# A change to a kernel

A Trainium2 kernel in raw Bass. Each change is traced through the code before it is run; then its result is given, and at the end why.

## The inputs

From the reference program:

~~~python
D_MODEL = 1024
BATCH = 1
SEQ = 256
DEPTH = 1
PLE_DIM = 256
HEAD_DIM = 64
FOX_HEADS = 8
RWKV_HEADS = 8
FOX_WIDTH = FOX_HEADS * HEAD_DIM
RWKV_WIDTH = RWKV_HEADS * HEAD_DIM
MIX_WIDTH = FOX_WIDTH + RWKV_WIDTH
Q_BLOCK = 128
DECAY_LORA = 64
ICLR_LORA = 64
GATE_LORA = 128
FOX_IN = 4 * FOX_WIDTH + FOX_HEADS
RWKV_IN = 3 * RWKV_WIDTH + DECAY_LORA + ICLR_LORA + GATE_LORA
IN_WIDTH = FOX_IN + RWKV_IN
FOX_SPLIT_IDX = (FOX_WIDTH, 2 * FOX_WIDTH, 3 * FOX_WIDTH, 4 * FOX_WIDTH)
RWKV_SPLIT_IDX = (RWKV_WIDTH, 2 * RWKV_WIDTH, 3 * RWKV_WIDTH,
                  3 * RWKV_WIDTH + DECAY_LORA, 3 * RWKV_WIDTH + DECAY_LORA + ICLR_LORA)
N_EXPERTS = 32
TOP_K = 4
EXPERT_FF = 1024
SWIGLU_LIMIT = 7.0
SWIGLU_ALPHA = 1.702
MOE_BLOCK = 256
NORM_EPS = 1e-6
GN_EPS = 64e-5
kernel_name = "fox_rwkv7_hybrid_moe_ple_block"
~~~

The reference program's inputs, by name, type and shape:

~~~text
x: float32 [1, 256, 1024]
p: float32 [1, 1, 256, 256]
mix_norm: float32 [1, 1024]
w_in: float32 [1, 1024, 3848]
fox_f_bias: float32 [1, 8]
fox_q_norm: float32 [1, 64]
fox_k_norm: float32 [1, 64]
rwkv_mu: float32 [1, 1792]
rwkv_w0: float32 [1, 512]
rwkv_w2: float32 [1, 64, 512]
rwkv_a0: float32 [1, 512]
rwkv_a2: float32 [1, 64, 512]
rwkv_g2: float32 [1, 128, 512]
rwkv_k_k: float32 [1, 512]
rwkv_k_a: float32 [1, 512]
rwkv_r_k: float32 [1, 8, 64]
rwkv_ln_w: float32 [1, 512]
rwkv_ln_b: float32 [1, 512]
w_out: float32 [1, 1024, 1024]
moe_norm: float32 [1, 1024]
w_router: float32 [1, 1024, 32]
b_router: float32 [1, 32]
w_gu: float32 [1, 32, 1024, 2048]
b_gu: float32 [1, 32, 2048]
w_down: float32 [1, 32, 1024, 1024]
b_down: float32 [1, 32, 1024]
ple_norm: float32 [1, 1024]
w_ple_gate: float32 [1, 1024, 1024]
w_ple_proj: float32 [1, 256, 1024]
final_norm: float32 [1024]
~~~

## The kernel

This version passes the check below. Parts that the changes do not touch are left out, as marked.

~~~python
from contextlib import ExitStack
import concourse.bass as bass
from concourse import mybir
F32 = mybir.dt.float32
F16 = mybir.dt.float16
I32 = mybir.dt.int32
ALU = mybir.AluOpType
ACT = mybir.ActivationFunctionType
AX = mybir.AxisListType
P = 128
D = 1024
SEQ = 256
TB = SEQ // P
KD = D // P
# ... lines 15 to 20 left out
NE = 32
TOPK = 4
# ... lines 23 to 29 left out
SLOTS = 64
NCH = SEQ // SLOTS
NITEM = NE + SEQ * TOPK // SLOTS
IW = NITEM + 1
NSLOT = 6
PW = 512
FAR = 1000.0
PLACE = (8, 9, 0, 1, 2, 10, 3, 6, 11, 7, 4, 5, 12, 13, 14)
NEXTRA = 3
PAD = -3.0e38
FOXW, RW0 = NHEAD * HD, 4 * NHEAD * HD + NHEAD
ZP = [(RW0 + 3 * FOXW, 256), (RW0 + FOXW, PW), (RW0, PW), (RW0 + 2 * FOXW, PW),
      (0, PW), (FOXW, PW), (3 * FOXW, PW), (2 * FOXW, PW)]
Z_PIECE = [0] * 2 + [1] * 4 + [2] * 4 + [3] * 4 + [4] * 4 + [5] * 4 + [6] * 4
NZ = len(Z_PIECE)
# ... lines 45 to 52 left out
CONST, NCONST = layout([("ident", P), ("blk", P), ("inclT", CH), ("strictT", CH), ("m0", CH)]
                       + [(f"m{k}T", CH) for k in range(6)]
                       + [("eye", CH), ("causal", 3 * P), ("reset", SEQ), ("tri", P), ("ones", SEQ),
                          ("iota_s", 2 * SLOTS), ("delta", NHEAD), ("iota_i", IW), ("thr", 1), ("eval", P),
# ... lines 57 to 77 left out
PE_STEPS += ["mean", "var", "xo00", "xo01", "T00", "xo10", "T01", "xo11", "T10", "lg0", "T11", "lg1", "pp0", "rank", "pp2",
             "rrT", "grT", "count", "pos", "ri", "gi", "ei"]
# ... lines 80 to 93 left out
    elif kind in ("t", "tt"):
# ... lines 95 to 107 left out
    elif kind in ("x", "y"):
        mixa += [f"{kind}{n}"]
DVE_STEPS = (["init", "hn0", "hn1"] + [f"hT{k}" for k in range(0, KD, 2)]
             + [f"sh{n}" for n in range(6)] + ["ksq", "scan"] + [f"sh{n}" for n in range(6, 10)] + ["kmax", "kk", "bprod"]
             + [f"sh{n}" for n in range(10, 14)] + ["tildes"]
             + mixv + ["wr", "cent", "vsq", "mix", "xo00", "xo01", "half0", "T00", "xo10", "half1", "T01", "xo11",
                       "sel0", "sel1", "rt", "top", "gr", "rr", "rrT", "valid", "oh", "tabs"])
# ... lines 115 to 118 left out
def fox_rwkv7_moe_ple(nc, t, out):
    with ExitStack() as ctx:
        def sb(name, shape, dt=F32):
            return ctx.enter_context(nc.sbuf_tensor(name, shape, dt))
        def sem(name):
            return ctx.enter_context(nc.semaphore(name))
        PS = ctx.enter_context(nc.psum_tensor("PS", [P, 8, 512], F32))
        PSF = PS[:, :, :].rearrange("p b n -> p (b n)")
        ring = sb("ring", [P, NSLOT, KD * PW])
        con = sb("con", [P, NCONST])
        prm = sb("prm", [P, NPARAM])
        xq = sb("xq", [P, TB * D])
        hT = sb("hT", [P, KD, SEQ])
        B = sb("B", [P, 15, D])
# ... lines 133 to 140 left out
        S = sb("S", [P, 2, NJ * HD])
        XU = sb("XU", [P, 2, NJ * HD])
        WC = sb("WC", [P, NJ * NC])
        col = sb("col", [P, 32])
        epsc = sb("epsc", [P, 4])
        EI = sb("EI", [1, 64], I32)
        RI = sb("RI", [P, IW, TB])
        GI = sb("GI", [P, IW, TB])
        bT = FG[:, :, :].rearrange("p a b -> p (a b)")[0:2 * NE, :]
        def c_(name):
            return con[:, CONST[name][0]:CONST[name][1]]
# ... lines 152 to 161 left out
            return PS[:, b, 0:w]
        def banks16(b):
            return PSF[:, b * 512:b * 512 + 1024].rearrange("p (g c) -> p g c", g=16)
        def two(b):
            return PSF[:, b * 512:b * 512 + 1024]
        xs = xq[:, :].rearrange("p (b d) -> p b d", b=TB)
        QT = xq[:, 0:D].rearrange("p (j t) -> p j t", j=NJ)
        KT = xq[:, D:2 * D].rearrange("p (j t) -> p j t", j=NJ)
        hn = B[:, PLACE[0]:PLACE[0] + 2, :]
        AR = B[:, PLACE[10]:PLACE[10] + 2, :].rearrange("p a n -> p (a n)").rearrange("p (g s c) -> p g s c", g=16, s=2)
        rzf = rz[:, :, :].rearrange("p a b -> p (a b)")[:, 0:1024]
        att = rz[:, :, :].rearrange("p a b -> p (a b)")[:, 0:768].rearrange("p (s n) -> p s n", s=2)
        lzf = LZ[:, :, :].rearrange("p a b -> p (a b)")[:, 0:384]
        mixT = hT
# ... lines 176 to 184 stand in the diff
        ht2 = hT[:, :, :].rearrange("p a b -> p (a b)")
        bdn = con[:, CONST["blk"][0]:CONST["blk"][0] + D]
        e_g, e_s, e_l, e_act = (ht2[:, 512 * a:512 * a + 512] for a in range(4))
        fv2 = FV[:, :, :].rearrange("p a b -> p (a b)")
        xT, aT = fv2[:, 0:512], fv2[:, 512:1024]
        PM = rzf[:, 0:TB * SLOTS].rearrange("p (b t) -> p b t", b=TB)
        PG = rzf[:, 128:128 + 2 * TB * SLOTS].rearrange("p (b t) -> p b t", b=TB)
        GTs = rzf[:, 512:768]
        OHB = rzf[0:2 * NE, 768:768 + SLOTS]
        ysb = B[:, 14, 0:512]
        Xg = B[:, 14, 512:1024]
        LG = S[:, 1, 0:72].rearrange("p (b e) -> p b e", b=TB)
        LGR = S[:, 1, 72:144].rearrange("p (b e) -> p b e", b=TB)
        TOP = S[:, 1, 144:160].rearrange("p (b n) -> p b n", b=TB)
        CQ, CK, CKh = lora[:, 0:SEQ], lora[:, SEQ:2 * SEQ], lora[:, 2 * SEQ:3 * SEQ]
        tmp8 = rzf[0:8, 0:768].rearrange("p (s t) -> p s t", s=3)
        R = S[:, 0, :].rearrange("p (s e) -> p s e", e=NE)
        RR = aT.rearrange("p (s e) -> p s e", e=NE)
        RRT, GRT = lora[:, 0:SEQ], lora[:, SEQ:2 * SEQ]
        SEL4 = lora[:, 2 * SEQ:3 * SEQ].rearrange("p (b n) -> p b n", b=TB)
        OH = lora[:, 768:768 + IW]
        EF = lora[:, 848:848 + IW]
        s_x = [sem(f"x{b}_landed") for b in range(TB)]
        s_in = sem("constants_landed")
        s_aux = sem("small_weights_landed")
        s_slot = [sem(f"slot{i}_landed") for i in range(NSLOT)]
# ... lines 211 to 217 stand in the diff
        s_gf = sem("final_gain_landed")
        s_pe = sem("tensor_steps_done")
        s_dve = sem("vector_steps_done")
        s_act = sem("scalar_steps_done")
        s_vl = sem("vector_op_done")
        s_al = sem("scalar_op_done")
        s_used = sem("expert_pieces_used")
        s_sel = sem("selection_built")
        s_ohb = sem("expert_one_hot_built")
        s_gath = sem("tokens_gathered")
        s_xg = sem("gathered_tokens_in_sbuf")
        s_xtp = sem("gathered_tokens_transposed")
        s_xT = sem("transposed_tokens_in_sbuf")
        s_gtp = sem("gate_matrix_transposed")
        s_gt = sem("gate_matrix_in_sbuf")
        s_glu = sem("glu_clamped")
        s_sig = sem("glu_sigmoid_done")
        s_eact = sem("expert_activation_done")
        s_atp = sem("activation_transposed")
        s_aT = sem("transposed_activation_in_sbuf")
        s_ysb = sem("expert_output_in_sbuf")
        s_scat = sem("expert_output_added")
        s_tpe = sem("tail_tensor_steps_done")
        s_tdve = sem("tail_vector_steps_done")
        s_tact = sem("tail_scalar_steps_done")
        s_out = sem("output_stored")
# ... lines 244 to 263 left out
        @block.sync
        def _(sp):
            for b in range(TB):
                sp.dma_start(xs[:, b, :], t["x"][:, b * D:(b + 1) * D]).then_inc(s_x[b], 16)
            sp.dma_start(con[:, :], t["con"]).then_inc(s_in, 16)
            sp.dma_start(prm[:, :], t["prm"]).then_inc(s_in, 16)
            def piece(n, src, cols):
                sp.dma_start(ring[:, n % NSLOT, 0:KD * cols], src).then_inc(s_slot[n % NSLOT], 16)
            for n in range(NSLOT):
                piece(n, t[f"wz{n}"], ZP[n][1])
                if n == 0:
                    sp.dma_start(lora[:, :], t["lora"]).then_inc(s_aux, 16)
                    sp.dma_start(wff[:, :, :], t["wff"].rearrange("p (k n) -> p k n", k=KD)).then_inc(s_aux, 16)
# ... lines 277 to 283 stand in the diff
            piece(6, t["wz6"], PW)
            after(5)
            piece(7, t["wz7"], PW)
            after(9)
            first_item(2)
            after(13)
            first_item(3)
            after(17)
            sp.dma_start(ring[:, 4, :], t["wo"][0]).then_inc(s_slot[4], 16)
            after(21)
            sp.dma_start(ring[:, 5, :], t["wo"][1]).then_inc(s_slot[5], 16)
            after(25)
            first_item(0)
            after(NZ + 2)
            first_item(1)
            sp.wait_ge(s_pe, pe_at[f"sc{NHEAD - 1}"])
# ... lines 300 to 344 stand in the diff
            sp.wait_ge(s_tact, tact_at["out10"])
            store(1, 0)
            sp.wait_ge(s_tdve, tdve_at["out11"])
            store(1, 1)
            sp.wait_ge(s_tact, tact_at["out01"])
            store(0, 1)
            sp.wait_ge(s_tdve, tdve_at["out00"])
            store(0, 0)
            sp.wait_ge(s_out, 16 * 4)
        @block.tensor
        def _(pe):
            def fin(mm, name):
                finish(mm, "pe", name)
            ident = c_("ident")
            blk = c_("blk")
# ... lines 360 to 368 left out
            def z(n, halves=(0, 1)):
# ... lines 370 to 376 left out
                first = n >= NZ or n == 0 or Z_PIECE[n - 1] != piece
                if first and n != NZ:
                    pe.wait_ge(s_slot[piece % NSLOT], 16 * (piece // NSLOT + 1))
# ... lines 380 to 382 left out
                w = ring[:, piece % NSLOT, 0:KD * width].rearrange("p (k c) -> p k c", k=KD)
# ... lines 384 to 419 left out
            def per_head(b0, lhs, rhs, n=CH):
                for g in range(16):
                    for h2 in range(2):
                        rows = slice(64 * h2, 64 * h2 + 64)
                        f = PSF[rows, b0 * 512 + g * n:b0 * 512 + (g + 1) * n]
                        mm = pe.matmul(f, lhs(rows, g), rhs(rows, g), start=True, stop=True)
# ... lines 426 to 499 left out
            def state(kind, c):
                def both(b0, pairs):
                    for j in range(NJ):
                        g = j * NC + c
                        for i, (lhs, rhs) in enumerate(pairs):
                            for h2 in range(2):
                                rows = slice(64 * h2, 64 * h2 + 64)
                                mm = pe.matmul(PS[rows, b0, j * 64:(j + 1) * 64], lhs(rows, g, j), rhs(rows, g, j),
                                               start=(i == 0), stop=(i == len(pairs) - 1))
# ... lines 509 to 545 left out
            def w_out(b, q, ks):
                w = ring[:, 4 + q, :].rearrange("p (k c) -> p k c", k=KD)
# ... lines 548 to 555 left out
            pe.wait_ge(s_slot[4], 32)
# ... lines 557 to 559 left out
            pe.wait_ge(s_slot[5], 32)
# ... lines 561 to 593 left out
            def project_late(b):
                for k in range(2):
                    mm = pe.matmul(bank(6 + b), pTt[:, k, b * P:(b + 1) * P], wproj1[k], start=(k == 0), stop=(k == 1))
# ... lines 597 to 599 left out
            pe.matmul(PS[:, 4, 0:NE], c_("tri"), R[:, 2, :], start=True, stop=True)
            pe.matmul(PS[:, 4, NE:2 * NE], c_("ones")[:, 0:P], R[:, 2, :], start=True, stop=False)
# ... lines 602 to 605 left out
            fin(pe.matmul(PS[:, 4, NE:2 * NE], c_("tri"), R[:, 3, :], start=False, stop=True), "rank")
# ... lines 607 to 609 left out
            def overflow_rows():
# ... lines 611 to 617 left out
                fin(mm, "grT")
                for b in range(TB):
                    mm = pe.matmul(PS[:, 5, 0:1], SEL4[:, b, :], c_("ones")[:, 0:1], start=(b == 0), stop=(b == 1))
                fin(mm, "count")
            def overflow_places():
                pe.wait_ge(s_dve, dve_at["valid"])
                fin(pe.matmul(PS[:, 0, 0:1], c_("tri"), col[:, 20:21], start=True, stop=True), "pos")
            def overflow_tables():
                pe.wait_ge(s_dve, dve_at["oh"])
                pe.wait_ge(s_act, act_at["grT"])
                for b in range(TB):
                    mm = pe.matmul(PS[:, 4, b * 64:b * 64 + IW], RRT[:, b * P:(b + 1) * P], OH, start=True, stop=True)
                fin(mm, "ri")
                for b in range(TB):
# ... lines 632 to 638 stand in the diff
                    for q in range(2):
                        rows = slice(NE * (2 * q + b), NE * (2 * q + b) + NE)
                        pe.matmul(bank(2 * q + b), GRT[rows, b * P:(b + 1) * P], bdn[rows, q * 512:(q + 1) * 512],
                                  start=True, stop=True)
            def gather(n):
                pe.wait_ge(s_sel, n)
                for b in range(TB):
                    for h in range(2):
                        mm = pe.matmul(PS[64 * h:64 * h + 64, 6, :], PM[:, b, :], xs[:, b, 512 * h:512 * h + 512],
                                       start=(b == 0), stop=(b == TB - 1))
                mm.then_inc(s_gath, 1)
            def turn(n):
                pe.wait_ge(s_xg, n)
                for c in range(4):
                    mm = pe.transpose(PS[:, 6, c * P:(c + 1) * P], Xg[:, c * P:(c + 1) * P], ident)
                mm.then_inc(s_xtp, 1)
            def scatter():
                for b in range(TB):
                    for q in range(2):
                        rows = slice(64 * q, 64 * q + 64)
                        mm = pe.matmul(bank(2 * q + b), GTs[rows, b * P:(b + 1) * P], ysb[rows, :],
                                       start=False, stop=False, skip_group_check=True)
                mm.then_inc(s_scat, 1)
            def scatter_last():
                for b in range(TB):
                    for q in range(2):
                        rows = slice(64 * q, 64 * q + 64)
# ... lines 666 to 681 stand in the diff
                                       start=(first and k == 0), stop=(q % 2 == 1 and k == 3))
                mm.then_inc(s_used, 1)
# ... lines 684 to 690 stand in the diff
                    for s in range(2):
                        pe.matmul(PS[64 * h:64 * h + 64, 6 + s, :], OHB[NE * s:NE * s + NE, :],
                                  bT[NE * s:NE * s + NE, 512 * h:512 * h + 512], start=True, stop=False)
                def former():
                    pe.wait_ge(s_ysb, i)
                    pe.wait_ge(s_gt, i)
                    scatter()
                def gate_matrix():
                    pe.wait_ge(s_glu, i + 1)
                    for b in range(TB):
                        mm = pe.transpose(PS[:, 5, b * P:(b + 1) * P], PG[:, b, :], ident)
                    mm.then_inc(s_gtp, 1)
                for q in range(4):
# ... lines 704 to 710 stand in the diff
                    former()
                if not last:
                    gate_matrix()
                if last:
                    pe.wait_ge(s_ple1, 32)
                    project_late(0)
                pe.wait_ge(s_eact, i + 1)
                for c in range(4):
                    mm = pe.transpose(PS[:, 7, c * P:(c + 1) * P], e_act[:, c * P:(c + 1) * P], ident)
                mm.then_inc(s_atp, 1)
# ... lines 721 to 742 stand in the diff
            project_late(1)
            def last_transposes(b, q):
                pe.wait_ge(s_tdve, tdve_at[f"x3{b}{q}"])
                for k in range(4):
                    a = (4 * q + k) * P
                    mm = pe.transpose(PS[:, 4 + q, k * P:(k + 1) * P], xs[:, b, a:a + P], ident)
                finish(mm, "tpe", f"t{b}{q}")
            def gates(b, q, ks, c0=0, c1=PW):
                w = wgate[:, q, :].rearrange("p (k c) -> p k c", k=KD)
                for k in ks:
                    mm = pe.matmul(PS[:, 2 * q + b if c0 == 0 else 4, 0:c1 - c0], hT[:, k, b * P:(b + 1) * P], w[:, k, c0:c1],
                                   start=(k == 0), stop=(k == KD - 1))
                return mm
            last_transposes(0, 0)
# ... lines 757 to 772 left out
        def _(act):
            chain = [0]
            def link(ins):
                chain[0] += 1
                ins.then_inc(s_al, 1)
                act.wait_ge(s_al, chain[0])
            def fin(ins, name):
                finish(ins, "act", name)
# ... lines 781 to 784 left out
            def inverse_root(dst, ss, bias):
                link(act.activation(dst, ss, ACT.Ln, bias=bias, scale=1.0 / D))
# ... lines 787 to 832 left out
            link(act.activation(flat(7), flat(7), ACT.Ln, scale=2.0 ** 30))
# ... lines 834 to 839 left out
            fin(act.activation(flat(5), two(4), ACT.Copy), "g")
# ... lines 841 to 844 left out
            fin(act.activation(flat(3), two(4), ACT.Copy), "vp")
            def rsqrt(dst, src, eps_col):
                link(act.activation(dst, src, ACT.Ln, bias=eps_col, scale=1.0 / HD))
                return act.activation(dst, dst, ACT.Exp, scale=-0.5)
            for kind, n in MIX_ORDER:
# ... lines 850 to 859 left out
                elif kind in ("bp", "kp"):
                    i, b0 = {"bp": (6, 6), "kp": (7, 4)}[kind]
                    pe_done(f"{kind}0")
                    fin(act.activation(flat(i), two(b0), ACT.Copy), kind)
                elif kind == "qss":
                    pe_done("qss0")
                    fin(rsqrt(rzf, two(0), eps), "qrs")
                elif kind == "kss":
                    pe_done("kss0")
                    fin(rsqrt(rzf, two(2), eps), "krs")
                elif kind == "q":
                    pe_done(f"q{n}")
                    fin(act.activation(flat(4), two(4), ACT.Copy), f"q{n}")
# ... lines 873 to 892 left out
            fin(rsqrt(flat(1), two(6), epsc[:, 1:2]), "gsd")
# ... lines 894 to 918 left out
            def projected(b):
                pe_done(f"pp{2 * b}")
                fin(act.activation(PP[:, b, 0:PW], bank(2 + b), ACT.Copy), f"pp{2 * b}")
# ... lines 922 to 931 left out
            def item(i, last=False):
                act.wait_ge(s_glu, i + 1)
                act.activation(e_s, e_g, ACT.Sigmoid, scale=SALPHA).then_inc(s_sig, 1)
                act.wait_ge(s_atp, i + 1)
                act.activation(aT, bank(7), ACT.Copy).then_inc(s_aT, 1)
                if not last:
                    gathered(i + 2)
                act.wait_ge(s_used, 6 * i + 6)
                act.activation(ysb, bank(4), ACT.Copy).then_inc(s_ysb, 1)
            item(0)
            act.wait_ge(s_dve, dve_at["tabs"])
            last_item = act.value_load(EI[0:1, NITEM + 1:NITEM + 2], min_val=NE - 1, max_val=NITEM - 1)
            with act.Fori(1, last_item) as i:
                item(i)
            item(last_item, last=True)
            def fin_t(ins, name):
                finish(ins, "tact", name)
            def square(name, n, src, at):
                fin_t(act.activation(junk[:, at:at + src.shape[-1]], src, ACT.Square, accum_out=col[:, n:n + 1]), name)
            def transposed(b):
# ... lines 952 to 956 left out
                for q in range(2):
                    act.wait_ge(s_tdve, tdve_at[f"x3{b}{q}"])
                    square(f"sq{b}{q}", 2 * b + q, xs[:, b, q * PW:(q + 1) * PW], PW * (2 * b + q))
            def root(name, dst, ss, bias):
                fin_t(act.activation(dst, ss, ACT.Ln, bias=bias, scale=1.0 / D), f"ln{name}")
                act.wait_ge(s_tact, tact_at[f"ln{name}"])
                fin_t(act.activation(dst, dst, ACT.Exp, scale=-0.5), f"rstd{name}")
            def gated(g, b, c0, c1, bank_, at):
                act.wait_ge(s_tpe, tpe_at[f"gate{g}"])
                fin_t(act.activation(gate[:, b * D + c0:b * D + c1], PS[:, bank_, at:at + c1 - c0],
                                     ACT.Sigmoid, scale=col[:, 4 + b:5 + b]), f"gate{g}")
            def squared(g, b, c0, c1):
                act.wait_ge(s_tdve, tdve_at[f"x4{g}"])
                square(f"sq{g}", 20 + g, xs[:, b, c0:c1], 4 * PW + (PW * g if g < 3 else 3 * PW))
# ... lines 971 to 992 left out
            fin_t(act.activation(col[:, 14:15], col[:, 21:22], ACT.Ln, bias=col[:, 18:19], scale=1.0 / D), "lnA")
            act.wait_ge(s_tdve, tdve_at["sq4"])
            fin_t(act.activation(col[:, 15:16], col[:, 24:25], ACT.Ln, bias=col[:, 19:20], scale=1.0 / D), "lnB")
# ... lines 996 to 999 left out
            fin_t(act.activation(xs[:, 1, 0:PW], xs[:, 1, 0:PW], ACT.Copy, scale=col[:, 15:16]), "out10")
            fin_t(act.activation(xs[:, 0, PW:D], xs[:, 0, PW:D], ACT.Copy, scale=col[:, 14:15]), "out01")
        @block.vector
        def _(v):
            chain = [0]
            def link(ins):
                chain[0] += 1
                ins.then_inc(s_vl, 1)
                v.wait_ge(s_vl, chain[0])
            def fin(ins, name):
                finish(ins, "dve", name)
                v.wait_ge(s_dve, dve_at[name])
# ... lines 1012 to 1017 left out
            def bc(name, g=16):
                return c_(name).unsqueeze(1).to_broadcast([P, g, CH])
# ... lines 1020 to 1032 left out
            def shift(n):
                dst = LZ[:, n, :] if n < 2 else b4((1, 0, 2)[(n - 2) // 4])[:, (n - 2) % 4, :]
                act_done(f"z{n}")
                link(tt(dst, rz[:, n % 4, 0:SEQ], rz[:, n % 4, 1:SEQ + 1], ALU.subtract))
                fin(v.scalar_tensor_tensor(out=dst, in0=dst, scalar=p_("mu", n), in1=rz[:, n % 4, 1:SEQ + 1],
                                           op0=ALU.mult, op1=ALU.add), f"sh{n}")
# ... lines 1039 to 1042 left out
            link(ins)
            fin(tt(flat(7), flat(6), flat(6), ALU.mult), "ksq")
            act_done("swaa")
            for j in range(NJ):
                ins = v.tensor_tensor_scan(b4(8)[:, j, :], c_("reset"), b4(3)[:, j, :], 0.0, ALU.mult, ALU.add)
            link(ins)
# ... lines 1049 to 1052 left out
            fin(v.tensor_scalar(flat(7), two(6), 1e-24, None, ALU.max), "kmax")
            act_done("nk")
            fin(tt(flat(6), flat(6), flat(7), ALU.mult), "kk")
            for j in range(NJ):
                ins = v.tensor_scalar(b4(10)[:, j, :], b4(4)[:, j, :], -1.0, p_("k_a", j), ALU.add, ALU.mult)
            link(ins)
            link(v.scalar_tensor_tensor(out=flat(1), in0=flat(10), scalar=1.0, in1=flat(1),
                                        op0=ALU.add, op1=ALU.mult))
            for j in range(NJ):
                ins = v.scalar_tensor_tensor(out=b4(7)[:, j, :], in0=b4(0)[:, j, :], scalar=p_("r_k", j),
# ... lines 1063 to 1072 left out
            link(tt(flat(4), flat(4), flat(6), ALU.mult))
            link(tt(flat(4), flat(4), flat(8), ALU.mult))
            pe_done("bn")
            fin(tt(flat(0), two(6), flat(2), ALU.mult), "tildes")
            def blocks4():
                return PSF[:, 2048:4096].rearrange("p (g s c) -> p g s c", g=16, s=2)
            def normalise(off, name, scale, step):
                link(tt(xq[:, off:off + D], xq[:, off:off + D], rzf, ALU.mult))
                fin(v.tensor_scalar(xq[:, off:off + D], xq[:, off:off + D], p_(name), scale, ALU.mult, ALU.mult), step)
# ... lines 1082 to 1091 left out
            for kind, n in MIX_ORDER:
                if kind == "z" and n == NZ:
                    link(v.memset(lora[:, 0:2 * SEQ], 0.0))
# ... lines 1095 to 1098 left out
                    link(v.tensor_scalar(tmp8[:, 1, :], tmp8[:, 0, :], -1.0, None, ALU.mult))
                    link(tt(tmp8[:, 1, :], tmp8[:, 0, :], tmp8[:, 1, :], ALU.max))
                    fin(v.tensor_scalar(tmp8[:, 2, :], tmp8[:, 0, :], 0.0, None, ALU.min), "ffabs")
                elif kind == "z" and n == NZ - 3:
                    act_done(f"z{n}")
                    fin(tt(rzf, xq[:, 0:D], xq[:, 0:D], ALU.mult), "qsq")
                elif kind == "z" and n == NZ + 1:
                    act_done("ffl")
                    link(tt(tmp8[:, 0, :], tmp8[:, 2, :], tmp8[:, 1, :], ALU.subtract))
                    link(v.tensor_tensor_scan(CQ[0:8, :], c_("ones")[0:8, :], tmp8[:, 0, :], 0.0, ALU.mult, ALU.add))
# ... lines 1109 to 1113 left out
                elif kind == "qss":
                    act_done("qrs")
                    normalise(0, "qn", HD ** -0.5, "qn")
                    fin(tt(rzf, xq[:, D:2 * D], xq[:, D:2 * D], ALU.mult), "ksqf")
                elif kind == "kss":
                    act_done("krs")
                    normalise(D, "kn", 1.0, "kn")
# ... lines 1121 to 1128 left out
                elif kind == "aa":
                    pe_done("aa0")
                    tt(b16(8), banks16(4), bc("m0"), ALU.mult)
                    link(tt(b16(14), b16(9), bc("m0T"), ALU.mult))
                    tt(b16(8), b16(8), bc("eye"), ALU.add)
                    fin(tt(b16(14), b16(14), bc("eye"), ALU.add), "aa")
# ... lines 1135 to 1137 left out
                elif kind == "t":
                    pe_done(f"t{n}")
                    fin(tt(flat(8), two(6), flat(8), ALU.add), f"t{n}")
                elif kind == "tt":
                    pe_done(f"tt{n}")
                    fin(tt(flat(14), two(4), flat(14), ALU.add), f"tt{n}")
                elif kind == "sc":
# ... lines 1145 to 1148 left out
                    link(tt(a, PS[:, n % 2, 0:3 * P], c_("causal"), ALU.add))
                    v.tensor_reduce(col[:, m:m + 1], a[:, 0:P], AX.X, ALU.max)
                    link(v.tensor_reduce(col[:, m + 1:m + 2], a[:, P:3 * P], AX.X, ALU.max))
# ... lines 1152 to 1154 left out
                elif kind == "pt":
                    act_done(f"p{n}")
                    a, u = att[:, n % 2, :], 26 + 2 * (n % 2)
                    link(v.reciprocal(col[:, u:u + 2], col[:, u:u + 2]))
                    v.tensor_scalar(a[:, 0:P], a[:, 0:P], col[:, u:u + 1], None, ALU.mult)
                    fin(v.tensor_scalar(a[:, P:3 * P], a[:, P:3 * P], col[:, u + 1:u + 2], None, ALU.mult), f"pr{n}")
                elif kind == "o" and n % 2:
# ... lines 1162 to 1164 left out
                    fin(v.scalar_tensor_tensor(out=mixT[:, j, :], in0=FG[:, j, :], scalar=1.0, in1=PS[:, 3, 0:SEQ],
                                               op0=ALU.add, op1=ALU.mult), f"o{n}")
# ... lines 1167 to 1169 left out
                elif kind == "d":
# ... lines 1171 to 1173 left out
                    link(tt(S[:, (n + 1) % 2, :], PS[:, 7, 0:256], S[:, n % 2, :], ALU.add))
# ... lines 1175 to 1182 left out
            fin(v.scalar_tensor_tensor(out=flat(8), in0=two(4), scalar=-1.0 / HD, in1=flat(8),
                                       op0=ALU.mult, op1=ALU.add), "cent")
            fin(tt(flat(1), flat(8), flat(8), ALU.mult), "vsq")
            act_done("gsd")
            link(tt(flat(8), flat(8), flat(1), ALU.mult))
            for j in range(NJ):
                ins = v.tensor_scalar(b4(8)[:, j, :], b4(8)[:, j, :], p_("ln_w", j), p_("ln_b", j), ALU.mult, ALU.add)
            link(ins)
            link(tt(flat(8), flat(8), flat(0), ALU.add))
            fin(tt(mixT[:, NJ:2 * NJ, :], b4(8), b4(5), ALU.mult), "mix")
            v.wait_ge(s_x2, 16)
            def add_mix(b, q):
                pe_done(f"xo{b}{q}")
                dst = xs[:, b, q * 512:(q + 1) * 512]
                fin(tt(dst, bank(2 * q + b), dst, ALU.add), f"xo{b}{q}")
# ... lines 1198 to 1201 left out
            def half_mean(b):
                act_done(f"sq{b}0")
                fin(v.tensor_scalar(col[:, 6 + b:7 + b], col[:, 2 * b:2 * b + 1], 1.0 / D, EPS, ALU.mult, ALU.add), f"half{b}")
            SEL, EX, RT = R[:, 2:4, :], R[:, 4:6, :], R[:, 6:8, :]
            def choose(b):
                act_done(f"rx{b}")
                pe_done(f"lg{b}")
                link(v.scalar_tensor_tensor(out=LG[:, b, 0:NE], in0=PS[:, b, 0:NE], scalar=col[:, 4 + b:5 + b], in1=brt[:, :],
                                            op0=ALU.mult, op1=ALU.add))
                link(v.max(TOP[:, b, :], LG[:, b, 0:NE]))
                link(v.memset(TOP[:, b, TOPK:8], PAD))
                link(v.match_replace(LGR[:, b, :], TOP[:, b, :], LG[:, b, :], PAD))
# ... lines 1214 to 1224 left out
            def tab(T, i, b):
                return T[:, i, b:b + 1] if isinstance(i, int) else T[:, bass.ds(i, 1), b]
            def select(i):
                for b in range(TB):
                    ins = v.tensor_scalar(PM[:, b, :], c_("iota_s")[:, 0:SLOTS], tab(RI, i, b), col[:, 4 + b:5 + b],
                                          ALU.is_equal, ALU.mult)
                ins.then_inc(s_sel, 1)
            def one_hot(i):
                e = float(i) if isinstance(i, int) else EF[0:2 * NE, bass.ds(i, 1)]
                v.tensor_scalar(OHB, c_("eval")[0:2 * NE, 0:SLOTS], e, None, ALU.is_equal).then_inc(s_ohb, 1)
# ... lines 1235 to 1242 left out
            fin(v.scalar_tensor_tensor(out=RT, in0=PS[:, 4, 0:2 * NE].rearrange("p (b e) -> p b e", b=TB), scalar=FAR,
                                       in1=SEL, op0=ALU.add, op1=ALU.mult), "rt")
            for b in range(TB):
                ins = v.tensor_scalar(PM[:, b, :], c_("iota_s")[:, 0:SLOTS], RT[:, b, 0:1], col[:, 4 + b:5 + b],
                                      ALU.is_equal, ALU.mult)
# ... lines 1248 to 1251 left out
            link(tt(EX, EX, SEL, ALU.mult))
            link(v.tensor_reduce(col[:, 14:16], EX, AX.X, ALU.add))
            link(v.reciprocal(col[:, 16:18], col[:, 14:16]))
            for b in range(TB):
                ins = v.tensor_scalar(EX[:, b, :], EX[:, b, :], col[:, 16 + b:17 + b], None, ALU.mult)
            link(ins)
            v.tensor_copy(GI[:, 0:NE, :].rearrange("p e b -> p b e"), EX)
            for b in range(TB):
                v.tensor_copy(RR[:, 8 + 4 * b:12 + 4 * b, :], EX[:, b, :].unsqueeze(1).to_broadcast([P, NCH, NE]))
                ins = v.tensor_copy(SEL4[:, b, :].rearrange("p (c e) -> p c e", c=NCH),
                                    SEL[:, b, :].unsqueeze(1).to_broadcast([P, NCH, NE]))
            fin(ins, "gr")
            for b in range(TB):
                ins = tt(RR[:, 4 * b:4 * b + 4, :], RT[:, b, :].unsqueeze(1).to_broadcast([P, NCH, NE]),
                         c_("far").rearrange("p (c e) -> p c e", c=NCH), ALU.add)
            fin(ins, "rr")
            gathered_turned(1)
            def overflow_places():
                pe_done("rrT")
                fin(v.tensor_copy(RRT, PS[:, 2, 0:SEQ]), "rrT")
                pe_done("count")
                fin(v.tensor_scalar(col[:, 20:21], PS[:, 5, 0:1], c_("thr"), None, ALU.is_gt), "valid")
# ... lines 1274 to 1287 stand in the diff
                if not last:
                    select(i + 1)
                for b in range(TB):
                    v.tensor_scalar(PG[:, b, :], c_("iota_s"), tab(RI, i, b), tab(GI, i, b),
                                    ALU.is_equal, ALU.mult)
                if first:
                    overflow_places()
                v.wait_ge(s_used, 6 * i + 2)
                if not last:
                    one_hot(i + 1)
                v.tensor_scalar(e_g, bank(6), LIMIT, None, ALU.min).then_inc(s_glu, 1)
                if first:
                    overflow_one_hot()
                v.wait_ge(s_sig, i + 1)
                tt(e_s, e_g, e_s, ALU.mult)
                if first:
                    overflow_tables()
                v.wait_ge(s_used, 6 * i + 4)
                v.tensor_scalar(e_l, bank(7), LIMIT, -LIMIT, ALU.min, ALU.max).then_inc(s_vl, 1)
                v.wait_ge(s_vl, i + (base + 1))
                v.scalar_tensor_tensor(out=e_act, in0=e_l, scalar=1.0, in1=e_s, op0=ALU.add, op1=ALU.mult)\
                    .then_inc(s_eact, 1)
                v.wait_ge(s_gtp, i + 1)
                if not first:
                    v.wait_ge(s_scat, i)
# ... lines 1313 to 1319 stand in the diff
            with v.Fori(1, last_item) as i:
                item(i)
            item(last_item, last=True)
            def fin_t(ins, name):
                finish(ins, "tdve", name)
                v.wait_ge(s_tdve, tdve_at[name])
            def add_experts(b, q):
                v.wait_ge(s_tpe, tpe_at[f"s{b}"])
                dst = xs[:, b, q * PW:(q + 1) * PW]
                fin_t(tt(dst, bank(2 * q + b), dst, ALU.add), f"x3{b}{q}")
            def last_turned(b):
                v.wait_ge(s_tpe, tpe_at[f"t{b}0"])
                a = PARAM["ple"][0]
# ... lines 1333 to 1340 left out
            for b in range(TB):
                v.wait_ge(s_tact, tact_at[f"sq{b}0"])
                fin_t(v.tensor_scalar(col[:, 12 + b:13 + b], col[:, 2 * b:2 * b + 1], 1.0 / D, EPS, ALU.mult, ALU.add), f"half{b}")
            def gated(g, b, c0, c1):
                sig = gate[:, b * D + c0:b * D + c1]
                p = PP[:, b, c0:c1] if c0 < PW else PS[:, 6 + b, c0 - PW:c1 - PW]
                v.wait_ge(s_tact, tact_at[f"gate{g}"])
                v.wait_ge(s_tpe, tpe_at["pl1"])
                fin_t(tt(sig, p, sig, ALU.mult), f"gp{g}")
                fin_t(tt(xs[:, b, c0:c1], xs[:, b, c0:c1], sig, ALU.add), f"x4{g}")
            def apply_gain(b, q, name):
                dst = xs[:, b, q * PW:(q + 1) * PW]
                fin_t(tt(dst, dst, gfin[:, q * PW:(q + 1) * PW], ALU.mult), name)
            def scaled(b, q, name):
                dst = xs[:, b, q * PW:(q + 1) * PW]
                fin_t(v.scalar_tensor_tensor(out=dst, in0=dst, scalar=col[:, 14 + b:15 + b], in1=gfin[:, q * PW:(q + 1) * PW],
# ... lines 1357 to 1360 left out
            fin_t(v.tensor_scalar(col[:, 18:19], col[:, 20:21], 1.0 / D, EPS, ALU.mult, ALU.add), "part0")
# ... lines 1362 to 1369 left out
            fin_t(tt(col[:, 19:20], col[:, 22:23], col[:, 23:24], ALU.add), "sum1")
            fin_t(v.tensor_scalar(col[:, 19:20], col[:, 19:20], 1.0 / D, EPS, ALU.mult, ALU.add), "part1")
            gated(4, 1, 768, 1024)
            last = xs[:, 1, 768:1024]
            fin_t(v.scalar_tensor_tensor(out=gate[:, 0:256], in0=last, scalar=1.0, in1=last, op0=ALU.mult, op1=ALU.mult,
# ... lines 1375 to 1378 left out
def constants(np):
# ... lines 1380 to 1396 left out
    put("ones", 1.0)
# ... lines 1398 to 1400 left out
    put("iota_i", np.arange(IW)[None, :])
# ... lines 1402 to 1406 left out
def kernel(**inputs):
# ... lines 1408 to 1430 left out
    host = {"x": chunks(a["x"][0]), "con": constants(np), "prm": prm,
            "lora": np.concatenate([np.concatenate([a["rwkv_w2"][0], a["rwkv_a2"][0]], 0), a["rwkv_g2"][0]], 1),
            "wff": chunks(w_in[:, 4 * FOXW:4 * FOXW + NHEAD]), "wr": chunks(a["w_router"][0]),
            "brt": rep(a["b_router"]), "gfin": rep(a["final_norm"]),
            "pT": chunks(a["p"][0, 0].T), "wproj": np.stack([chunks(a["w_ple_proj"][0][:, q * PW:(q + 1) * PW]) for q in range(2)]),
            "wo": np.stack([chunks(a["w_out"][0][:, q * PW:(q + 1) * PW]) for q in range(2)]),
            "wgate": np.stack([chunks(a["w_ple_gate"][0][:, q * PW:(q + 1) * PW]) for q in range(2)])}
# ... lines 1438 to 1440 left out
    dn = a["w_down"][0].reshape(NE, 2, 4, P, D).transpose(0, 1, 3, 2, 4).reshape(NE, 2, P, 4 * D)
    host["we"] = np.concatenate([gu, dn], 1)
# ... lines 1443 to 1450 left out
    out = nc.dram_tensor("out_0", (SEQ, D), F32, kind="ExternalOutput").ap()
    fox_rwkv7_moe_ple(nc, t, out.rearrange("(b p) d -> p b d", p=P))
    r = run(nc, [arrays], core_ids=[0])
    return r.results[0]["out_0"].reshape(1, SEQ, D)
~~~

## The check

Each version is built for the chip and then run in the instruction-level simulator with its race detector on. The run must end, and the outputs must be finite and agree with the reference within bounds. A version can fail by a data race, a semaphore race, a deadlock, NaN or inf, wrong values, a read of memory that it has not written, or a refusal by the build. The simulator fills memory that was never written with NaN and refuses most reads of bytes that still belong to an earlier tile.

## Change 1, to the kernel above

~~~diff
--- before.py
+++ after.py
@@ -176,9 +176,9 @@
         PP = B[:, 12:14, :]
         extra = [B[:, 4 * a:4 * a + 4, :].rearrange("p a n -> p (a n)") for a in range(NEXTRA)]
         h2T = B[:, 12:14, :].rearrange("p a n -> p (a n)").rearrange("p (k t) -> p k t", k=KD)
-        wgate = ring[:, 0:2, :]
-        gfin = ring[:, 2, 0:D]
-        gate, junk = ring[:, 3, 0:2 * D], ring[:, 4, :]
+        wgate = ring[:, 3:5, :]
+        gfin = ring[:, 5, 0:D]
+        gate, junk = ring[:, 0, 0:2 * D], ring[:, 1, :]
         wproj0 = hT[:, :, :].rearrange("p a b -> p (a b)")[:, 0:2 * PW].rearrange("p (k n) -> p k n", k=2)
         wproj1 = LZ[:, :, :].rearrange("p a b -> p (a b)"), lora[:, 0:PW]
         pTt = XU[:, :, :].rearrange("p a n -> p (a n)").rearrange("p (k t) -> p k t", k=2)
@@ -211,7 +211,7 @@
         s_bd = sem("b_down_landed")
         s_x2 = sem("x_again_landed")
         s_bt = sem("expert_bias_landed")
-        s_extra = [sem(f"extra{a}_landed") for a in range(NEXTRA)]
+        s_we = [sem(f"expert_piece{q}_landed") for q in range(6)]
         s_ple = sem("layer_projection_landed")
         s_ple1 = sem("layer_projection_second_half_landed")
         s_gate = [sem(f"gate_weights{q}_landed") for q in range(2)]
@@ -277,7 +277,7 @@
                     sp.dma_start(wr[:, :, :], t["wr"].rearrange("p (k n) -> p k n", k=KD)).then_inc(s_aux, 16)
                     sp.dma_start(brt[:, :], t["brt"]).then_inc(s_aux, 16)
             def first_item(q):
-                sp.dma_start(ring[:, q, :], t["we"][0, q]).then_inc(s_slot[q], 16)
+                sp.dma_start(ring[:, q, :], t["we"][0, q]).then_inc(s_we[q], 16)
             def after(n):
                 sp.wait_ge(s_pe, pe_at[f"z{n}"])
             after(1)
@@ -300,45 +300,44 @@
             sp.dma_start(xq[:, :], t["x"]).then_inc(s_x2, 16)
             sp.wait_ge(s_pe, pe_at[f"y{NC - 1}"])
             for a in range(2):
-                sp.dma_start(extra[a], t["we"][1, 3 + a]).then_inc(s_extra[a], 16)
+                sp.dma_start(extra[a], t["we"][1, 3 + a]).then_inc(s_we[3 + a], 16)
             sp.wait_ge(s_dve, dve_at[f"o{NHEAD - 1}"])
             sp.dma_start(bT, t["bT"]).then_inc(s_bt, 16)
             sp.wait_ge(s_pe, pe_at["var"])
             sp.dma_start(bdn, t["bdn"]).then_inc(s_bd, 16)
             sp.dma_start(pTt.rearrange("p k t -> p (k t)"), t["pT"]).then_inc(s_ple, 16)
             sp.wait_ge(s_dve, dve_at["mix"])
-            sp.dma_start(extra[2], t["we"][1, 5]).then_inc(s_extra[2], 16)
+            sp.dma_start(extra[2], t["we"][1, 5]).then_inc(s_we[5], 16)
             sp.wait_ge(s_pe, pe_at["xo10"])
             first_item(4)
             sp.wait_ge(s_pe, pe_at["xo11"])
             sp.dma_start(wproj0.rearrange("p k n -> p (k n)"), t["wproj"][0]).then_inc(s_ple, 16)
             first_item(5)
-            def expert_piece(i, q):
-                sp.dma_start(ring[:, q, :], t["we"][i, q]).then_inc(s_slot[q], 16)
-            for q in range(3):
+            def place(q, odd):
+                return extra[q - 3] if odd and q >= 3 else ring[:, q, :]
+            for q in range(6):
                 sp.wait_ge(s_used, q + 1)
-                expert_piece(1, q)
-            for q in range(3, 6):
-                sp.wait_ge(s_used, q + 1)
-                expert_piece(2, q)
-            for q in range(3):
-                sp.wait_ge(s_used, 6 + q + 1)
-                expert_piece(2, q)
-                if q == 0:
-                    for k in range(2):
-                        sp.dma_start(wproj1[k], t["wproj"][1, :, k * PW:(k + 1) * PW]).then_inc(s_ple1, 16)
+                sp.dma_start(place(q, q < 3), t["we"][1 if q < 3 else 2, q]).then_inc(s_we[q], 16)
+            sp.wait_ge(s_used, 7)
+            for k in range(2):
+                sp.dma_start(wproj1[k], t["wproj"][1, :, k * PW:(k + 1) * PW]).then_inc(s_ple1, 16)
             sp.wait_ge(s_dve, dve_at["tabs"])
-            last_item = sp.value_load(EI[0:1, NITEM + 1:NITEM + 2], min_val=NE - 1, max_val=NITEM - 1)
-            with sp.Fori(2, last_item) as i:
-                e = sp.value_load(EI[0:1, bass.ds(i + 1, 1)], min_val=0, max_val=NE - 1)
-                for q in range(6):
-                    sp.wait_ge(s_used, 6 * i + (q + 1))
-                    sp.dma_start(ring[:, q, :], t["we"][bass.ds(e, 1), q, :, :].rearrange("a p n -> (a p) n"))\
-                        .then_inc(s_slot[q], 16)
+            last_pair = sp.value_load(EI[0:1, NITEM + 2:NITEM + 3], min_val=NE // 2 - 1, max_val=NITEM // 2 - 1)
+            def stage(i, odd, qs=range(6)):
+                e = [sp.value_load(EI[0:1, bass.ds(i + a, 1)], min_val=0, max_val=NE - 1) for a in range(1 + (len(qs) > 3))]
+                for q in qs:
+                    sp.wait_ge(s_used, 6 * i + (q - 5))
+                    sp.dma_start(place(q, odd == (q < 3)), t["we"][bass.ds(e[q // 3], 1), q, :, :].rearrange("a p n -> (a p) n"))\
+                        .then_inc(s_we[q], 16)
+            with sp.Fori(1, last_pair) as p:
+                stage(2 * p, False)
+                stage(2 * p + 1, True)
+            stage(2 * last_pair, False)
+            stage(2 * last_pair + 1, True, range(3))
             for q in range(2):
-                sp.wait_ge(s_used, 6 * last_item + (q + 1))
+                sp.wait_ge(s_used, 12 * last_pair + (q + 4))
                 sp.dma_start(wgate[:, q, :], t["wgate"][q]).then_inc(s_gate[q], 16)
-            sp.wait_ge(s_used, 6 * last_item + 3)
+            sp.wait_ge(s_used, 12 * last_pair + 6)
             sp.dma_start(gfin, t["gfin"]).then_inc(s_gf, 16)
             def store(b, q):
                 sp.dma_start(out[:, b, q * PW:(q + 1) * PW], xs[:, b, q * PW:(q + 1) * PW]).then_inc(s_out, 16)
@@ -632,7 +631,7 @@
                     mm = pe.matmul(PS[:, 2, b * 64:b * 64 + IW], GRT[:, b * P:(b + 1) * P], OH, start=True, stop=True)
                 fin(mm, "gi")
                 pe.matmul(PS[:, 1, 0:IW], c_("eval"), OH, start=True, stop=True)
-                fin(pe.matmul(PS[0:1, 1, NITEM + 1:NITEM + 2], col[:, 20:21], c_("ones")[:, 0:1], start=True, stop=True), "ei")
+                fin(pe.matmul(PS[0:1, 1, NITEM + 1:NITEM + 2], col[:, 21:22], c_("ones")[:, 0:1], start=True, stop=True), "ei")
             def start_sums():
                 pe.wait_ge(s_bd, 16)
                 for b in range(TB):
@@ -666,16 +665,10 @@
                         mm = pe.matmul(bank(2 * q + b), GTs[rows, b * P:(b + 1) * P], ysb[rows, :],
                                        start=False, stop=False, skip_group_check=True)
                     finish(mm, "tpe", f"s{b}")
-            LANDED = (2, 2, 1, 1, 2, 2)
-            def product(i, q, bank_, lhs, first):
-                if isinstance(i, int) and i == 1 and q >= 3:
-                    weights = extra[q - 3]
-                    pe.wait_ge(s_extra[q - 3], 16)
-                else:
-                    weights = ring[:, q, :]
-                    later = q >= 3 and not (isinstance(i, int) and i == 0)
-                    pe.wait_ge(s_slot[q], 16 * i + 16 * (LANDED[q] + 1 - later))
+            def product(i, odd, q, bank_, lhs, first):
+                weights = extra[q - 3] if odd and q >= 3 else ring[:, q, :]
                 w = weights.rearrange("p (k h c) -> p k h c", k=4, h=2)
+                pe.wait_ge(s_we[q], 16 * i + 16)
                 for k in range(4):
                     for h in range(2):
                         mm = pe.matmul(PS[64 * h:64 * h + 64, bank_, :], lhs(4 * (q % 2) + k), w[:, k, h, :],
@@ -684,7 +677,7 @@
             def half_of(T):
                 return lambda k: T[:, k % 4 * P + k // 4 * SLOTS:k % 4 * P + k // 4 * SLOTS + SLOTS]
             x_of, act_of = half_of(xT), half_of(aT)
-            def item(i, first=False, last=False):
+            def item(i, odd, first=False, last=False):
                 pe.wait_ge(s_ohb, i + 1)
                 pe.wait_ge(s_xT, i + 1)
                 for h in range(2):
@@ -704,7 +697,7 @@
                     if last and q == 3:
                         former()
                         gate_matrix()
-                    product(i, q, 6 + q // 2, x_of, False)
+                    product(i, odd, q, 6 + q // 2, x_of, False)
                     if first and q < 3:
                         (overflow_rows, overflow_places, overflow_tables)[q]()
                 if not first and not last:
@@ -721,22 +714,25 @@
                 if not last:
                     gather(i + 2)
                 pe.wait_ge(s_aT, i + 1)
-                product(i, 4, 4, act_of, True)
+                product(i, odd, 4, 4, act_of, True)
                 if not last:
                     turn(i + 2)
-                product(i, 5, 4, act_of, False)
+                product(i, odd, 5, 4, act_of, False)
             gather(1)
             project(1, 1)
             turn(1)
             pe.wait_ge(s_bt, 16)
-            item(0, first=True)
+            item(0, False, first=True)
             pe.wait_ge(s_dve, dve_at["tabs"])
             start_sums()
-            item(1)
-            last_item = pe.value_load(EI[0:1, NITEM + 1:NITEM + 2], min_val=NE - 1, max_val=NITEM - 1)
-            with pe.Fori(2, last_item) as i:
-                item(i)
-            item(last_item, last=True)
+            item(1, True)
+            last_pair = pe.value_load(EI[0:1, NITEM + 2:NITEM + 3], min_val=NE // 2 - 1, max_val=NITEM // 2 - 1)
+            with pe.Fori(1, last_pair) as p:
+                item(2 * p, False)
+                item(2 * p + 1, True)
+            item(2 * last_pair, False)
+            last_item = 2 * last_pair + 1
+            item(last_item, True, last=True)
             pe.wait_ge(s_ysb, last_item + 1)
             pe.wait_ge(s_gt, last_item + 1)
             scatter_last()
@@ -1274,14 +1270,17 @@
             def overflow_one_hot():
                 pe_done("pos")
                 link(v.tensor_copy(col[:, 21:22], PS[:, 0, 0:1]))
-                fin(v.tensor_scalar(OH, c_("iota_i"), col[:, 21:22], col[:, 20:21], ALU.is_equal, ALU.mult), "oh")
+                link(v.tensor_scalar(OH, c_("iota_i"), col[:, 21:22], col[:, 20:21], ALU.is_equal, ALU.mult))
+                fin(v.tensor_reduce(col[:, 21:22], OH[:, 0:IW - 1].rearrange("p (n two) -> p n two", two=2)[:, :, 0],
+                                    AX.X, ALU.add), "oh")
             def overflow_tables():
                 pe_done("ei")
                 v.tensor_copy(RI[:, NE:IW, :], PS[:, 4, 0:128].rearrange("p (b i) -> p i b", b=TB)[:, NE:IW, :])
                 v.tensor_copy(GI[:, NE:IW, :], PS[:, 2, 0:128].rearrange("p (b i) -> p i b", b=TB)[:, NE:IW, :])
                 v.tensor_copy(EF, PS[:, 1, 0:IW])
                 v.tensor_copy(EI[0:1, 0:NITEM + 1], PS[0:1, 1, 0:NITEM + 1])
-                fin(v.tensor_scalar(EI[0:1, NITEM + 1:NITEM + 2], PS[0:1, 1, NITEM + 1:NITEM + 2], -1.0, None, ALU.add),
+                v.tensor_scalar(EI[0:1, NITEM + 1:NITEM + 2], PS[0:1, 1, NITEM + 1:NITEM + 2], 2.0, -1.0, ALU.mult, ALU.add)
+                fin(v.tensor_scalar(EI[0:1, NITEM + 2:NITEM + 3], PS[0:1, 1, NITEM + 1:NITEM + 2], -1.0, None, ALU.add),
                     "tabs")
             def item(i, first=False, last=False):
                 v.wait_ge(s_gath, i + 1)
@@ -1313,7 +1312,7 @@
                 v.tensor_copy(GTs, PS[:, 5, 0:SEQ]).then_inc(s_gt, 1)
                 if not last:
                     gathered_turned(i + 2)
-            base = chain[0] + 1
+            base = chain[0] + 2
             item(0, first=True)
             assert chain[0] == base
             last_item = v.value_load(EI[0:1, NITEM + 1:NITEM + 2], min_val=NE - 1, max_val=NITEM - 1)
~~~

### Trace

1. Hunks in order.
   - Aliases: `wgate` moves to ring slots 3-4, `gfin` to slot 5, `gate` and `junk` to slots 0 and 1.
   - Semaphores: `s_extra` goes; `s_we[q]`, one per expert piece 0-5, comes in.
   - `first_item(q)` now increments `s_we[q]` instead of `s_slot[q]`.
   - SP queue: the `extra` loads increment `s_we[3..5]`; `place`, `stage` and a loop over pairs replace `expert_piece`; the tail waits become `12 * last_pair + ...`.
   - PE "ei": the product reads `col[:, 21:22]` instead of column 20.
   - PE `product`: weights are chosen by `odd`, and every wait is `s_we[q] >= 16 * i + 16`.
   - PE `item` gains `odd`; the PE loop runs over pairs.
   - DVE: a reduce over even columns of `OH` into column 21, an extra link, `EI[49]` and `EI[50]`, and `base = chain[0] + 2`.

2. Constants. NITEM = 32 + 256*4/64 = 48 and IW = 49. `EI` holds 64, so index `NITEM + 2` = 50 is inside. `OH[:, 0:48]` splits evenly into 24 pairs. The reduce, summed over the partitions by the "ei" product, gives c, the number of even items present. Then `EI[49]` = 2c - 1 and `EI[50]` = c - 1. With 32 to 48 items, c is 16 to 24, so last_item is 31 to 47 and last_pair is 15 to 23, matching the `value_load` limits. An odd item total adds one padding item, whose `OH` column is zero; its gate row from `GI` is then zero, so it adds nothing. The DVE linking is consistent: the masked `OH` is linked before the reduce reads it, and column 21 is read by that linked instruction before being overwritten. `base` grows by the one added link, and the assert checks it.

3. Do the pair loop's addresses follow the items? In `stage(2, False)`, q = 0-2 gives `place(q, False)`, so ring slots take item 2 from `e[0]`; q = 3-5 gives `place(q, True)`, so `extra` takes item 3 from `e[1]`. In `stage(3, True)`, q = 0-2 loads item 3 into the ring and q = 3-5 loads item 4 into ring slots 3-5. PE reads ring for even items and `extra` for odd ones at q >= 3. The last stages bring pieces 3-5 of item 2*last_pair + 1 and then its pieces 0-2. Addresses agree at first, middle and last trips.

4. Is a buffer overwritten while still read? The wait is `6 * i + (q - 5)`. For `stage(2)`, q = 0 it is 7: piece 0 of item 1 is used. For q = 3 it is 10: piece 3 of item 1, the last reader of `extra[0]`, is used. For `stage(3)`, q = 3 it is 16: piece 3 of item 2, the last reader of ring slot 3, is used. At the tail, `12 * last_pair + 4` is the use of piece 3 by the last even item, so `wgate` in slot 3 is safe; +5 and +6 cover slots 4 and 5. Slots 0 and 1 are last read by the final item, and `junk` is written after `x3...` steps that follow the final scatter. These waits close the overwrite question.

5. Does the landing count name the right DMA? Totals first: for q = 3, increments are item 0, item 1, item 2 and so on, so 16 * (i + 1) is the total after item i in order. The totals agree, but a total that leaves out a load in flight does not by itself say which loads landed, unless the increments arrive in that order. The issue order on SP must be listed:
   - q = 0-2: `first_item(q)` precedes item 1, which waits `s_used >= q + 1`, reached only after PE waited for item 0's piece. Only one load per semaphore is in flight; ordered.
   - q = 3: `first_item(3)` comes after `after(13)`, and `extra[0]` after `y{NC - 1}`.
   - q = 4: `extra[1]` comes after `y{NC - 1}`, but `first_item(4)` only after `xo10`, which is later on the same queue.
   - q = 5: `extra[2]` comes after "mix" and `first_item(5)` after `xo11`.

6. Follow q = 4. `extra[1]` carries item 1 and raises `s_we[4]` to 16. Item 0 then calls `product(0, False, 4, ...)`, which reads `ring[:, 4, :]` after `pe.wait_ge(s_we[q], 16 * i + 16)`, that is 16. That threshold can be met wholly by `extra[1]`, and by itself says nothing of `first_item(4)`'s write to ring slot 4, where `wo[0]` was before. Is there some other wait that covers it? Other waits of item 0 in print (`s_ohb`, `s_xT`, `s_eact`, `s_aT`) concern tokens and activations, none of them the piece load. The earlier code had kept these two loads apart, on `s_slot[4]` and `s_extra[1]`. The same swap holds for q = 5.

7. Is q = 3, where the issue order is right, safe? Nothing in print makes SP wait for `first_item(3)` to land before `extra[0]` is issued; the `y{NC - 1}` wait is for a PE step that does not read that piece. So PE's first `s_we[3] >= 16` does not by itself say which of the two loads it counts. The Trainium skill's page on DMA states that two DMAs in flight sharing one semaphore can have the later one's early engine completions fill the earlier one's count, and that completion is not FIFO per issuing engine. Placement on the SP queue alone therefore does not close this.

8. Does the steady state repair itself? Item 2's piece 3 is issued at `s_used >= 4`, that is after item 0 used its piece 3. PE may not yet have met item 1's wait `s_we[3] >= 32` when item 2's load is issued. In the loop, `stage(2)` issues item 3's piece 3 after item 1 used its own, with item 2's load not necessarily waited for. Double buffering of pieces 3-5 on one semaphore lets two of its loads be outstanding on every trip. Pieces 0-2 have one buffer and stay ordered.

9. Could the run stop instead? The increments for each q total 16 per item, and SP's `s_used` thresholds for the piece loads always refer to earlier items. No cycle appears, and final counts reach every wait. The fault is not a hang.

10. Ranking. On PE the first wait in question is `s_we[3] >= 16` of item 0, on a semaphore that two loads raise. After it comes `s_we[4] >= 16`, where the wrong load is issued first. The first is purely a semaphore race; the second would also appear as a data race if the detector took same-queue DMA increments as ordered. Such an ambiguity would be present on every schedule, as the waits and increments are fixed in the code. The forecast is a semaphore race on `s_we[3..5]`, with a data race on ring slot 4 as the nearest alternative.

Verdict before the run: it fails with a semaphore race (chance of passing: 4 in 100).

### Result

The version failed with a data race.

~~~text
RaceCondition: Single-core race (core 0)
READ(ring) without proper synchronization with prior op WRITE(ring) that updates expert_piece5_landed to 32, but this READ only waited on expert_piece5_landed >= 16. The prior op is SDMA packets on HWDGE queue of SP (qSPDynamicHW) engines 0,1,2,3,4,5,6,7,8,9,10,11,12,13,14,15 (#31 on engine 0).
Prior Instruction I-98 :  SP DMACopy out=[dt.float32@ring_set+20480:[[24576, 128], [1, 4096]]] in=[dt.float32@in_we_set+2621440:[[4096, 128], [1, 4096]]] queue=qSPDynamicHW mode=Copy oob_is_err=True cce_op=AluOpType.bypass single_packet=False ant_dge_precooked=True  update:S[expert_piece5_landed]+=16
Current Instruction I-1990 :  PE Matmult wait:S[expert_piece5_landed]>=16 out=[dt.float32@PS_set+2048:[[4096, 64], [1, 512]]] in=[dt.float32@ring_set+20480:[[24576, 128], [1, 512]], dt.float32@FV_set+576:[[1024, 128], [1, 64]]] start_tensor_calc=False stop_tensor_calc=False tile_size=(128, 64) tile_position=(0, 0) 
~~~

## Why change 1 failed

Another version passed the same check. Against the failing version (the hunks that bear on the fault; 2 others are left out):

~~~diff
--- before.py
+++ after.py
@@ -212,6 +212,7 @@
         s_x2 = sem("x_again_landed")
         s_bt = sem("expert_bias_landed")
         s_we = [sem(f"expert_piece{q}_landed") for q in range(6)]
+        s_odd = [sem(f"odd_expert_piece{q}_landed") for q in range(3, 6)]
         s_ple = sem("layer_projection_landed")
         s_ple1 = sem("layer_projection_second_half_landed")
         s_gate = [sem(f"gate_weights{q}_landed") for q in range(2)]
@@ -300,14 +301,14 @@
             sp.dma_start(xq[:, :], t["x"]).then_inc(s_x2, 16)
             sp.wait_ge(s_pe, pe_at[f"y{NC - 1}"])
             for a in range(2):
-                sp.dma_start(extra[a], t["we"][1, 3 + a]).then_inc(s_we[3 + a], 16)
+                sp.dma_start(extra[a], t["we"][1, 3 + a]).then_inc(s_odd[a], 16)
             sp.wait_ge(s_dve, dve_at[f"o{NHEAD - 1}"])
             sp.dma_start(bT, t["bT"]).then_inc(s_bt, 16)
             sp.wait_ge(s_pe, pe_at["var"])
             sp.dma_start(bdn, t["bdn"]).then_inc(s_bd, 16)
             sp.dma_start(pTt.rearrange("p k t -> p (k t)"), t["pT"]).then_inc(s_ple, 16)
             sp.wait_ge(s_dve, dve_at["mix"])
-            sp.dma_start(extra[2], t["we"][1, 5]).then_inc(s_we[5], 16)
+            sp.dma_start(extra[2], t["we"][1, 5]).then_inc(s_odd[2], 16)
             sp.wait_ge(s_pe, pe_at["xo10"])
             first_item(4)
             sp.wait_ge(s_pe, pe_at["xo11"])
@@ -315,23 +316,26 @@
             first_item(5)
             def place(q, odd):
                 return extra[q - 3] if odd and q >= 3 else ring[:, q, :]
+            def landed(q, odd):
+                return s_odd[q - 3] if odd and q >= 3 else s_we[q]
             for q in range(6):
                 sp.wait_ge(s_used, q + 1)
-                sp.dma_start(place(q, q < 3), t["we"][1 if q < 3 else 2, q]).then_inc(s_we[q], 16)
+                sp.dma_start(place(q, q < 3), t["we"][1 if q < 3 else 2, q]).then_inc(landed(q, q < 3), 16)
             sp.wait_ge(s_used, 7)
             for k in range(2):
                 sp.dma_start(wproj1[k], t["wproj"][1, :, k * PW:(k + 1) * PW]).then_inc(s_ple1, 16)
             sp.wait_ge(s_dve, dve_at["tabs"])
-            last_pair = sp.value_load(EI[0:1, NITEM + 2:NITEM + 3], min_val=NE // 2 - 1, max_val=NITEM // 2 - 1)
+            pairs = sp.value_load(EI[0:1, NITEM + 2:NITEM + 3], min_val=NE // 2 - 2, max_val=NITEM // 2 - 2)
+            last_pair = pairs + 1
             def stage(i, odd, qs=range(6)):
                 e = [sp.value_load(EI[0:1, bass.ds(i + a, 1)], min_val=0, max_val=NE - 1) for a in range(1 + (len(qs) > 3))]
                 for q in qs:
                     sp.wait_ge(s_used, 6 * i + (q - 5))
                     sp.dma_start(place(q, odd == (q < 3)), t["we"][bass.ds(e[q // 3], 1), q, :, :].rearrange("a p n -> (a p) n"))\
-                        .then_inc(s_we[q], 16)
-            with sp.Fori(1, last_pair) as p:
-                stage(2 * p, False)
-                stage(2 * p + 1, True)
+                        .then_inc(landed(q, odd == (q < 3)), 16)
+            with sp.Fori(0, pairs) as p:
+                stage(2 * p + 2, False)
+                stage(2 * p + 3, True)
             stage(2 * last_pair, False)
             stage(2 * last_pair + 1, True, range(3))
             for q in range(2):
@@ -668,7 +672,12 @@
             def product(i, odd, q, bank_, lhs, first):
                 weights = extra[q - 3] if odd and q >= 3 else ring[:, q, :]
                 w = weights.rearrange("p (k h c) -> p k h c", k=4, h=2)
-                pe.wait_ge(s_we[q], 16 * i + 16)
+                if q < 3:
+                    pe.wait_ge(s_we[q], 16 * i + 16)
+                elif odd:
+                    pe.wait_ge(s_odd[q - 3], 8 * i + 8)
+                else:
+                    pe.wait_ge(s_we[q], 8 * i + 16)
                 for k in range(4):
                     for h in range(2):
                         mm = pe.matmul(PS[64 * h:64 * h + 64, bank_, :], lhs(4 * (q % 2) + k), w[:, k, h, :],
~~~

The message names `first_item(5)`: source offset 2621440 = 5 × 128 × 4096 is `t["we"][0, 5]`, destination 20480 = 5 × 4096 is ring slot 5. I-1990 opens item 0's `product(0, False, 5, 4, ...)`: output 2048 is bank 4.

SP issues `extra[2]` after "mix" and `first_item(5)` only after `xo11`. Both now increment `s_we[5]`, so `extra[2]` brings it to 16 and item 0's own load to 32. PE waits for `16 * i + 16`, 16 at i = 0. Item 1's weights release the read of slot 5 with item 0's load unconfirmed. In the passing kernel, `s_extra[2]` was separate, and `s_slot[5]` was awaited at 16 × 3 = 48: `wz5`, `wo[1]`, `first_item(5)`.

The repair cures it: `s_odd` takes the `extra` loads, and for pieces 3-5 the waits become `8 * i + 8` for odd items and `8 * i + 16` for even ones. Each buffer of pieces 3-5 gets its own semaphore, and its next load follows the last use.

A chip could be harmed: 16 can be reached while slot 5 is still being filled. The rule is the Trainium skill's DMA page: one semaphore per in-flight slot. The message shows a wait of 16 against a write that reaches 32.

The trace in hindsight. Step 6 reached the mechanism, and "The same swap holds for q = 5" names the reported pair. Step 10 went wrong: it ranked q = 3 first and called that "purely a semaphore race". The message stopped at neither q = 3 nor q = 4.

The printed issue order showed that the wait for piece 5 counts the wrong load. For q = 3, item 0's load comes first and brings the count to 16, so increments taken in queue order match the wait. For q = 5 they do not match even then, and nothing orders PE's read of slot 5 after the write.

Why q = 4 went unreported the printed lines do not settle, though `wproj0` is issued between `first_item(4)` and `first_item(5)`. The skill's DMA page denies that completion is FIFO per issuing engine, so issue order alone does not answer the questions of steps 7 and 8. The passing version keeps the loads into the two buffers on separate semaphores.

To carry over. When DMAs into two buffers are merged onto one semaphore, list their issue order and check that each wait counts the load into the buffer being read. If another buffer's load alone meets the wait and nothing else orders the read after its own load, forecast a race, on the semaphore or on those bytes.
